# A change to a kernel

A Trainium2 kernel in raw Bass. Each change is traced through the code before it is run; then its result is given, and at the end why.

## The inputs

From the reference program:

~~~python
D_MODEL = 1024
BATCH = 1
SEQ = 1024
DEPTH = 2
N_MIXERS = 2
N_CONV_LAYERS = (DEPTH + N_MIXERS - 1) // N_MIXERS
N_MLA_LAYERS = DEPTH // N_MIXERS
CONV_WIDTH = 3
N_HEADS = 8
Q_LORA_RANK = 384
KV_LORA_RANK = 256
QK_NOPE_DIM = 128
QK_ROPE_DIM = 64
QK_HEAD_DIM = QK_NOPE_DIM + QK_ROPE_DIM
V_HEAD_DIM = 128
LATENT_DIM = Q_LORA_RANK + KV_LORA_RANK + QK_ROPE_DIM
ROPE_THETA = 10000.0
Q_BLOCK = 128
N_GROUPS = 8
EXPERTS_PER_GROUP = 8
N_EXPERTS = N_GROUPS * EXPERTS_PER_GROUP
TOP_K = 2
D_FF_EXPERT = 384
MOE_BLOCK = 128
RMS_EPS = 1e-6
MAX_POS_OFFSET = 1024
kernel_name = 'hybrid_conv_mla_hier_moe_encoder'
_drawn_inputs = setup_inputs
def setup_inputs(seed: int = 0) -> dict:
    key = jax.random.key(seed)
    ks = iter(jax.random.split(key, 32))
    f32 = jnp.float32
    def w(shape, fan_in):
        return jax.random.normal(next(ks), shape, f32) * (fan_in ** -0.5)
    def gain(shape):
        return 1.0 + 0.02 * jax.random.normal(next(ks), shape, f32)
    x = jax.random.normal(next(ks), (BATCH, SEQ, D_MODEL), f32)
    offsets = jax.random.randint(next(ks), (BATCH, 1), 0, MAX_POS_OFFSET, dtype=jnp.int32)
    positions = offsets + jnp.arange(SEQ, dtype=jnp.int32)[None, :]
    nc, nm, L = N_CONV_LAYERS, N_MLA_LAYERS, DEPTH
    return {
        'x': x,
        'positions': positions,
        'conv_norm_w': gain((nc, D_MODEL)),
        'conv_w_in': w((nc, D_MODEL, 3 * D_MODEL), D_MODEL),
        'conv_k': w((nc, CONV_WIDTH, D_MODEL), CONV_WIDTH),
        'conv_w_out': w((nc, D_MODEL, D_MODEL), D_MODEL),
        'mla_norm_w': gain((nm, D_MODEL)),
        'mla_w_down': w((nm, D_MODEL, LATENT_DIM), D_MODEL),
        'mla_q_lat_norm': gain((nm, Q_LORA_RANK)),
        'mla_kv_lat_norm': gain((nm, KV_LORA_RANK)),
        'mla_w_q_up': w((nm, Q_LORA_RANK, N_HEADS * QK_HEAD_DIM), Q_LORA_RANK),
        'mla_w_kv_up': w((nm, KV_LORA_RANK, N_HEADS * (QK_NOPE_DIM + V_HEAD_DIM)), KV_LORA_RANK),
        'mla_q_head_norm': gain((nm, QK_HEAD_DIM)),
        'mla_k_head_norm': gain((nm, QK_HEAD_DIM)),
        'mla_w_out': w((nm, N_HEADS * V_HEAD_DIM, D_MODEL), N_HEADS * V_HEAD_DIM),
        'ffn_norm_w': gain((L, D_MODEL)),
        'router_w_group': w((L, D_MODEL, N_GROUPS), D_MODEL),
        'router_b_group': 0.01 * jax.random.normal(next(ks), (L, N_GROUPS), f32),
        'router_w_expert': w((L, D_MODEL, N_EXPERTS), D_MODEL),
        'router_b_expert': 0.01 * jax.random.normal(next(ks), (L, N_EXPERTS), f32),
        'exp_w_gate': w((L, N_EXPERTS, D_MODEL, D_FF_EXPERT), D_MODEL),
        'exp_w_up': w((L, N_EXPERTS, D_MODEL, D_FF_EXPERT), D_MODEL),
        'exp_w_down': w((L, N_EXPERTS, D_FF_EXPERT, D_MODEL), D_FF_EXPERT),
    }
def setup_inputs(seed=0):
    import zlib
    import numpy as np
    out = dict(_drawn_inputs(seed))
    spreads = {}
    factors = {'mla_norm_w': 8.0,
     'mla_q_lat_norm': 8.0,
     'mla_kv_lat_norm': 8.0,
     'mla_q_head_norm': 8.0,
     'mla_k_head_norm': 8.0,
     'router_b_group': 5.728,
     'router_b_expert': 4.174}
    for name, (base, spread) in spreads.items():
        noise = np.random.default_rng([zlib.crc32(name.encode()), seed]).standard_normal(out[name].shape)
        drawn = base * np.exp(spread * noise) if base else spread * noise
        out[name] = __import__('jax').numpy.asarray(drawn.astype(out[name].dtype))
    for name, factor in factors.items():
        out[name] = (out[name] * factor).astype(out[name].dtype)
    return out
~~~

## The kernel

This version passes the check below. Parts that the changes do not touch are left out, as marked.

~~~python
from contextlib import ExitStack
import numpy as np
import concourse.bass as bass
from concourse import mybir
F32 = mybir.dt.float32
I32 = mybir.dt.int32
BF16 = mybir.dt.bfloat16
F32R = mybir.dt.float32r
ALU = mybir.AluOpType
ACT = mybir.ActivationFunctionType
X = mybir.AxisListType.X
P = 128
D, S = 1024, 1024
KD = D // P
NT = S // P
EPS = 1e-6
BANK = 512
NE, NG, EG = 64, 8, 8
NL = NG + NE
FF = 384
# ... lines 21 to 23 left out
NH, NOPE, ROPE, VD = 8, 128, 64, 128
QD = NOPE + ROPE
QL, KVL = 384, 256
LAT = QL + KVL + ROPE
KQ, KKV = QL // P, KVL // P
HIGH, LOW = 0, 1
PARTS = ((HIGH, HIGH), (HIGH, LOW), (LOW, HIGH))
# ... lines 31 to 49 left out
class Core:
    def __init__(self, nc, ins, out, ctx):
# ... lines 52 to 62 left out
        self.turned = sb("turned", [P, 2, KD, P])
# ... lines 64 to 66 left out
        self.before = sb("before", [P, P], BF16)
# ... lines 68 to 75 left out
        self.rope_gain = sb("rope_gain", [P, 2, ROPE])
# ... lines 77 to 94 left out
        self.both = self.typed("both", at + piece.at[0], [P, NT, NE], BF16)
        piece(NT * NE // 2)
        self.earlier = self.typed("earlier", at + piece.at[0], [P, NT + 1, NE], BF16)
# ... lines 98 to 109 left out
        self.ps = ctx.enter_context(nc.psum_tensor("ps", [P, 8, BANK], F32))
# ... lines 111 to 134 left out
def bc(ap, axis, n):
    a = ap.unsqueeze(axis)
    shape = list(a.shape)
    shape[axis] = n
    return a.broadcast_to(shape)
# ... lines 140 to 149 left out
class Norm:
    def __init__(self, c, sems, which, route, banks, logit_bank=None, split=None):
# ... lines 152 to 154 left out
        def sems(name):
            return named(f"{name}_{which}")
# ... lines 157 to 220 left out
    def dve_evacuate_x(self, dve, t, g):
# ... lines 222 to 225 left out
        dve.tensor_tensor(c.turned[:, t % 2, 4 * g:4 * g + 4, :],
                          c.ps[:, self.banks[g], :].rearrange("p (a b) -> p a b", b=P),
                          bc(c.norm_w[:, self.w, 4 * g:4 * g + 4], 2, P),
                          ALU.mult).then_inc(self.evacuated, 1)
    def dve_evacuate(self, dve, t):
# ... lines 231 to 233 left out
        for g in range(2):
            dve.wait_ge(self.turns, 2 * t + g + 1)
            out = c.hT[:, 4 * g:4 * g + 4, t * P:(t + 1) * P]
            dve.tensor_tensor(out, c.ps[:, self.banks[g], :].rearrange("p (a b) -> p a b", b=P),
                              bc(c.norm_w[:, self.w, 4 * g:4 * g + 4], 2, P),
                              ALU.mult).then_inc(self.evacuated, 1)
    def dve_evacuate_split(self, dve, t):
        c = self.c
        cols = slice(t * P, (t + 1) * P)
        for g in range(2):
            dve.wait_ge(self.turns, 2 * t + g + 1)
            dve.tensor_tensor(self.split[:, 0, 4 * g:4 * g + 4, cols],
                              c.ps[:, self.banks[g], :].rearrange("p (a b) -> p a b", b=P),
                              bc(c.norm_w[:, self.w, 4 * g:4 * g + 4], 2, P), ALU.mult).then_inc(self.high_ready, 1)
        for g in range(2):
            dve.wait_ge(self.high_ready, 2 * t + g + 1)
            for j in range(4):
                k = 4 * g + j
                ins = dve.scalar_tensor_tensor(out=self.split[:, 1, k, cols], in0=c.ps[:, self.banks[g], j * P:(j + 1) * P],
                                               scalar=c.norm_w[:, self.w, k:k + 1], in1=self.split[:, 0, k, cols],
                                               op0=ALU.mult, op1=ALU.subtract)
            ins.then_inc(self.evacuated, 1)
    def pe_route(self, pe, t):
# ... lines 257 to 259 left out
        for k in range(KD):
            if k % 4 == 0:
                pe.wait_ge(self.evacuated, 2 * t + k // 4 + 1)
            ins = pe.matmul(c.ps[:, self.logit_bank, at:at + NL], c.turned[:, t % 2, k, :],
# ... lines 264 to 272 left out
    def dve_route(self, dve, t):
# ... lines 274 to 283 left out
        bias_g, bias_e = bc(c.bias[:, 0:NG], 1, 2), c.bias[:, NG:NL].rearrange("p (g j) -> p g j", j=EG)
# ... lines 285 to 292 left out
        def first_largest(out, values, s, m):
            reduce(m, values, ALU.max)
            tt(s, values, bc(m, 2, EG), ALU.is_equal)
            tt(s, s, bc(c.from_last[:, :], 1, 2), ALU.mult)
            reduce(m, s, ALU.max)
            tt(out, s, bc(m, 2, EG), ALU.is_equal)
# ... lines 299 to 303 left out
        tt(big[0], le, bc(group, 3, EG), ALU.mult, False)
        tt(big[1], bc(group, 3, EG), bc(bias_e, 1, 2), ALU.mult)
        reduce(small[2], big[0].rearrange("p t g j -> p t j g"), ALU.add, False)
        reduce(small[3], big[1].rearrange("p t g j -> p t j g"), ALU.add, False)
        tt(c.exps[:, 0, ts, :], lg, bc(tiny[0], 2, EG), ALU.subtract)
        tt(small[4], small[2], small[3], ALU.add, False)
        reduce(tiny[2], small[2], ALU.max)
        tt(c.exps[:, 1, ts, :], small[2], bc(tiny[2], 2, EG), ALU.subtract, False)
# ... lines 312 to 315 left out
        for k, pick in enumerate((first, second)):
            tt(c.chosen[:, k, ts, :].rearrange("p t (g j) -> p t g j", j=EG), bc(group, 3, EG), bc(pick, 2, NG),
# ... lines 318 to 320 left out
        for k in range(2):
            at = 2 * (k * NT + t)
            tiles = c.round_start[:, at:at + 4].rearrange("p (t a) -> p t a", a=2)[:, :, 0]
            tt(c.coded[:, k, ts, 0, :], c.chosen[:, k, ts, :], bc(tiles, 2, NE), ALU.mult, False)
# ... lines 325 to 334 left out
        self.sems = Sems(c.nc, f"weights{layer}")
# ... lines 336 to 360 left out
class OutProjection:
    def __init__(self, c, sems, norm, dram, yT, w_out, w_high, w_low, y_split, experts, sum_rows=None):
# ... lines 363 to 400 left out
    def low_w(self, eng, h):
        for q in range(2):
            eng.wait_ge(self.w_high_ready, 2 * h + q + 1)
            ks = slice(4 * q, 4 * q + 4)
            eng.tensor_tensor(self.w_low[:, h, ks, :], self.w_out[:, h, ks, :], self.w_high[:, h, ks, :],
                              ALU.subtract).then_inc(self.w_low_ready[h], 1)
# ... lines 407 to 428 left out
    def pool_program(self, pool):
        def low_y(t):
            pool.wait_ge(self.y_high_ready, t)
            pool.tensor_tensor(self.y_split[:, t % 2, LOW], self.yT[:, :, t * P:(t + 1) * P],
                               self.y_split[:, t % 2, HIGH], ALU.subtract).then_inc(self.y_low_ready, 1)
# ... lines 434 to 462 left out
    def pe_program(self, pe, y_ready):
        c = self.c
        def product(t, h):
# ... lines 466 to 475 left out
            else:
                pe.wait_ge(self.y_low_ready, t)
                pe.wait_ge(self.w_low_ready[h], 2)
                for k in range(KD):
                    for a, b in PARTS:
                        w = (self.w_high, self.w_low)[b]
                        last = pe.matmul(bank, self.y_split[:, t % 2, a, k, :], w[:, h, k, :],
                                         start=(k == 0 and a == b), stop=(k == KD - 1 and a == LOW))
# ... lines 484 to 501 left out
def conv_phase(c, experts, places):
    nc, ins = c.nc, c.ins
    sems = Sems(nc, "conv")
# ... lines 505 to 522 left out
    gc = c.turned[:, 0, :, :].rearrange("p k m -> p (k m)").rearrange("p (h m) -> p h m", h=2)
# ... lines 524 to 554 left out
    with nc.Block() as block:
        @block.sync
        def _(sp):
# ... lines 558 to 579 left out
            for layer in range(2):
                for half in range(2):
                    sp.dma_start(c.xw[:, layer, :, half],
                                 ins["ffn_norm_w"][layer].rearrange("(p h j) -> h p j", h=2, j=4)[half]).then_inc(small_loaded, 16)
# ... lines 584 to 597 left out
        def _(pool):
# ... lines 599 to 620 left out
            def low_part(u, j, slot):
                pool.wait_ge(w_high_ready, u + 1)
                pool.tensor_tensor(w_split[:, j, LOW, :, :], w_raw[:, slot, :, :], w_split[:, j, HIGH, :, :],
                                   ALU.subtract).then_inc(w_low_ready, 1)
# ... lines 625 to 700 left out
        def _(dve):
            def low_x(t):
                for g in range(2):
                    dve.wait_ge(x_high_ready, 2 * t + g + 1)
                    for j in range(4):
                        k, cols = 4 * g + j, slice(t * P, (t + 1) * P)
                        last = dve.scalar_tensor_tensor(out=hT_split[:, LOW, k, cols],
                                                        in0=c.ps[:, TURN_BANKS[t][g], j * P:(j + 1) * P],
                                                        scalar=c.norm_w[:, 0, k:k + 1], in1=hT_split[:, HIGH, k, cols],
                                                        op0=ALU.mult, op1=ALU.subtract)
# ... lines 711 to 732 left out
            def conv_tile(ct, i):
                step.at((ct + i) * 3)
                for h in range(HT):
                    n = HT * (ct + i) + h
                    cols = slice(h * BANK, (h + 1) * BANK)
                    dve.wait_ge(products, n + 1)
                    dve.tensor_tensor(gc[:, h, :], c.ps[:, 3 * h + 1, :], rstd_row_2[:, cols],
                                      ALU.mult).then_inc(gc_scaled, 1)
                    dve.tensor_tensor(gb[:, cols], c.ps[:, 3 * h, :], rstd_row[:, cols],
# ... lines 742 to 762 left out
        def _(pe):
# ... lines 764 to 783 left out
            def multiply(ct):
                for h in range(HT):
# ... lines 786 to 790 left out
                    for j in range(3):
                        if h == 0:
                            pe.wait_ge(w_low_ready, 3 * ct + j + 1)
                        for k in range(KD):
# ... lines 795 to 798 left out
                            for a, b in PARTS:
                                last = pe.matmul(c.ps[:, 3 * h + j, :], w_split[:, j, a, k, :],
                                                 hT_split[:, b, k, h * BANK:(h + 1) * BANK],
                                                 start=(k == 0 and a == b), stop=(k == KD - 1 and a == LOW))
# ... lines 803 to 816 left out
class LatentPlaces:
    LOW_AT, HIGH_AT, RING_AT, EARLY_AT = 7296, 7296 + KD * LAT, 7296 + 2 * KD * LAT, 23680
    def __init__(self, c, sems):
# ... lines 820 to 829 left out
        piece = c.carve(c.turned[:, :, :, :].rearrange("p a k m -> p (a k m)"))
        self.lat_gain = c.attn_gain[:, 0:KQ + KKV]
        self.qk_gain = c.attn_gain[:, KQ + KKV:]
        self.rope_gain = c.rope_gain
        self.piece_t = piece
        self.sems = sems
# ... lines 836 to 842 left out
    def load_small(self, sp):
# ... lines 844 to 848 left out
        for i, name in enumerate(("mla_q_head_norm", "mla_k_head_norm")):
            sp.dma_start(self.qk_gain[:, 2 * i:2 * i + 1], ins[name][0, 0:NOPE].rearrange("(p a) -> p a", a=1)).then_inc(loaded, 16)
# ... lines 851 to 859 left out
    def dve_low(self, dve):
        for k in range(KD):
            dve.wait_ge(self.high_ready, k + 1)
            dve.scalar_tensor_tensor(out=self.w_low[:, k, :], in0=self.w_lat[:, k, :],
                                     scalar=self.c.norm_w[:, 2, k:k + 1], in1=self.w_high[:, k, :],
                                     op0=ALU.mult, op1=ALU.subtract).then_inc(self.low_ready, 1)
def moe_phase(c, layer, experts, places=None):
    nc, ins = c.nc, c.ins
    sems = Sems(nc, f"moe{layer}")
    piece, w_gate_up, w_down = experts.piece, experts.gate_up, experts.down
    last = places is None
# ... lines 871 to 887 left out
    chosen, coded, earlier = c.chosen, c.coded, c.earlier
# ... lines 889 to 919 left out
    gate_up_copied = sems("gate_up_copied")
# ... lines 921 to 928 left out
    def done(g):
        return g + 1 + AHEAD
    def free(g):
        return done(g - 2)
# ... lines 933 to 940 left out
    with nc.Block() as block:
        @block.sync
        def _(sp):
# ... lines 944 to 947 left out
            def next_gate_up(g, slot):
                sp.wait_ge(gate_up_products, g + done(0))
# ... lines 950 to 963 left out
        def _(pool):
# ... lines 965 to 978 left out
            def scatter(g, e, slot, n):
                pool.wait_ge(y_copied, g + done(0))
# ... lines 981 to 1016 left out
        def _(act):
            act.activation(c.exps[:, :, :, :], c.exps[:, :, :, :], ACT.Exp).then_inc(exp_out, 1)
            for s in (gate_up_copied, silu_ready, y_copied):
                act.sem_inc(s, AHEAD)
            count = rounds(act)
            def copy_gate_up(g, slot):
                act.wait_ge(gate_up_products, g + done(0))
                act.wait_ge(h_turned, g + free(0))
                act.activation(gate_up[:, slot, :], c.ps[:, 2 + slot, 0:FF], ACT.Copy).then_inc(gate_up_copied, 1)
            def make_silu(g, slot):
                act.wait_ge(h_turned, g + done(0))
                act.wait_ge(hidden_ready, g + free(0))
                turned = c.ps[:, 4 + slot, 0:FF].rearrange("p (j m) -> p j m", m=P)
                act.activation(silu[:, slot, :, :], turned[:, :, 0:RANKS], ACT.Silu).then_inc(silu_ready, 1)
# ... lines 1031 to 1061 left out
        def _(dve):
# ... lines 1063 to 1073 left out
            def find_ranks(r):
                for k in range(2):
                    dve.tensor_tensor(onehot[:, k * NT:(k + 1) * NT, :], bc(rank[:, k, :], 2, P),
                                      bc(c.rank_of_col[:, :, :].rearrange("p a b -> p (a b)"), 1, NT),
                                      ALU.is_equal).then_inc(onehot_ready, 1)
            turn = tiny[:, 13:15, :]
            for k in range(2):
                tt(by_pick[:, k, :, :], c.picked[:, 1 + k, :, :], bc(c.from_last[:, :], 1, NT), ALU.mult)
                red(turn[:, k, :], by_pick[:, k, :, :], ALU.add)
            dve.wait_ge(counted, 1)
            tt(chosen_counts, chosen, bc(tok_counts, 1, 2), ALU.mult)
# ... lines 1085 to 1095 left out
            find_ranks(0)
# ... lines 1097 to 1121 left out
            def code_gates(chain):
                rest = gates[:, :, :]
                for part in range(GATE_PARTS - 1):
                    chain.sync(dve.tensor_copy(rounded[:, part, :, :], rest))
                    chain.sync(dve.tensor_copy(gate_parts[:, part, :, :], rounded[:, part, :, :]))
                    left = gate_rest if part == 0 else gate_parts[:, GATE_PARTS - 1, :, :]
                    chain.sync(dve.tensor_tensor(left, rest, gate_parts[:, part, :, :], ALU.subtract))
                    rest = left
                for k in range(2):
                    coded_k = dve.tensor_tensor(gate_coded[:, k, :, :, :], bc(chosen[:, k, :, :], 2, GATE_PARTS),
                                                bc(gate_parts[:, :, k, :].rearrange("p a t -> p t a"), 3, NE), ALU.mult)
                coded_k.then_inc(gates_coded, 1)
            count = rounds(dve)
            PER_ROUND = 5 + (25 if last else 0)
            def expert_x(g, slot):
                dve.wait_ge(x_turned, g + done(0))
                dve.wait_ge(gate_up_products, g + free(0))
                dve.tensor_tensor(xT[:, slot, :, :, :].rearrange("p j h m -> p (j h) m"),
                                  c.ps[:, slot, :].rearrange("p (a m) -> p a m", m=RANKS),
                                  bc(c.xw[:, layer, :, :].rearrange("p j h -> p (j h)"), 2, RANKS),
                                  ALU.mult).then_inc(xT_ready, 1)
            def expert_h(g, slot):
                dve.wait_ge(silu_ready, g + done(0))
                dve.wait_ge(y_products, g + down_done(-2))
                turned = c.ps[:, 4 + slot, 0:FF].rearrange("p (j m) -> p j m", m=P)
                dve.tensor_tensor(hidden[:, slot, :, :], silu[:, slot, :, :], turned[:, :, RANKS:P],
                                  ALU.mult).then_inc(hidden_ready, 1)
            with dve.Fori(0, count) as r:
                in_round = Chain(dve, round_step)
                in_round.at(r * PER_ROUND)
                code = c.ps[:, IDX_BANK, FF:FF + NE]
                dve.wait_ge(idx_products, r + 1)
                in_round.mark(dve.tensor_scalar(idx_f[:, 0, :], code, 2.0, c.upper_half[:, 0:1], ALU.mult, ALU.add))
                in_round.mark(dve.tensor_scalar(idx_f[:, 1, :], code, 0.5, 1e6, ALU.is_lt, ALU.mult))
                in_round.sync(dve.tensor_scalar(idx_f[:, 2, :], code, float(S) + 0.5, -2.0 * S, ALU.is_gt, ALU.mult))
                in_round.sync(dve.tensor_tensor(idx_f[:, 3, :], idx_f[:, 0, :], idx_f[:, 1, :], ALU.add))
                dve.wait_ge(y_stored, r * NE + AHEAD)
                dve.tensor_tensor(gather_idx[:, :], idx_f[:, 3, :], idx_f[:, 2, :], ALU.add).then_inc(idx_ready, 1)
                if not last:
                    dve.tensor_copy(scatter_idx[:, :], idx_f[:, 3, :]).then_inc(idx_ready, 1)
                in_round.sync(dve.tensor_scalar(rank_all, rank_all, -float(RANKS), None, ALU.add))
                g0 = r * NE
                if last:
                    make_gates(in_round)
                    code_gates(in_round)
# ... lines 1167 to 1173 stand in the diff
                assert in_round.n == PER_ROUND, in_round.n
                with dve.Fori(0, NE // 2 - 1) as pair:
                    e = pair * 2
                    for slot in range(2):
                        expert_x(g0 + e + slot + 1, 1 - slot)
                        expert_h(g0 + e + slot, slot)
# ... lines 1180 to 1185 stand in the diff
        @block.tensor
        def _(pe):
            for s in (x_turned, gate_up_products, h_turned):
                pe.sem_inc(s, AHEAD)
            pe.sem_inc(y_products, DOWN_AHEAD)
            tok = c.ps[:, 0, :]
            pe.matmul(tok, c.before[:, :], c.both[:, :, :].rearrange("p t e -> p (t e)"), start=True, stop=False)
            pe.matmul(tok, c.ones[:, :], earlier[:, 0:NT, :].rearrange("p t e -> p (t e)"),
                      start=False, stop=True).then_inc(counted, 1)
            pe.matmul(c.ps[:, 1, 0:NE], c.ones[:, :], earlier[:, NT, :], start=True, stop=True).then_inc(counted, 1)
            def index_products(r):
                for n in range(2 * NT):
                    if n % NT == 0:
                        pe.wait_ge(onehot_ready, 2 * r + n // NT + 1)
                    for part in range(2):
                        last_ = pe.matmul(c.ps[:, IDX_BANK, FF:FF + NE], onehot[:, n, :],
                                          coded[:, n // NT, n % NT, part, :], start=(n + part == 0),
                                          stop=(n == 2 * NT - 1 and part == 1))
                last_.then_inc(idx_products, 1)
            def spread_gates(r):
                pe.wait_ge(gates_coded, r + 1)
                for n in range(2 * NT):
                    for part in range(GATE_PARTS):
                        last_ = pe.matmul(c.ps[:, IDX_BANK, FF + NE:FF + 2 * NE], onehot[:, n, :],
                                          gate_coded[:, n // NT, n % NT, part, :], start=(n + part == 0),
                                          stop=(n == 2 * NT - 1 and part == GATE_PARTS - 1))
                last_.then_inc(gate_products, 1)
            index_products(0)
            count = rounds(pe)
            pe.wait_ge(cleared, 1)
            def turn_x(g, slot):
                pe.wait_ge(gather_done[slot], g * 8 + (16 - 8 * slot))
                pe.wait_ge(xT_ready, g + free(0))
                rows = gathered[:, slot, :].rearrange("p (m j) -> p j m", j=4)
                for j in range(4):
                    last_ = pe.transpose(c.ps[:, slot, j * P:(j + 1) * P], rows[:, j, :], c.ident[:, :])
                last_.then_inc(x_turned, 1)
            def gate_and_up(g, slot, w_slot):
                pe.wait_ge(xT_ready, g + done(0))
                pe.wait_ge(w_gate_up_loaded[w_slot], g * 8 + (32 - 8 * w_slot))
                pe.wait_ge(gate_up_copied, g + free(0))
                for half in range(2):
                    for j in range(4):
                        for i, row in enumerate((0, RANKS)):
                            last_ = pe.matmul(c.ps[row:row + RANKS, 2 + slot, 0:FF], xT[:, slot, j, half, :],
                                              w_gate_up[w_slot][:, i, (4 * half + j) * FF:(4 * half + j + 1) * FF],
                                              start=(half + j == 0), stop=(half == 1 and j == 3))
                last_.then_inc(gate_up_products, 1)
            def turn_h(g, slot):
                pe.wait_ge(gate_up_copied, g + done(0))
                pe.wait_ge(hidden_ready, g + free(0))
                rows = gate_up[:, slot, :].rearrange("p (m j) -> p j m", j=KF)
                for j in range(KF):
                    last_ = pe.transpose(c.ps[:, 4 + slot, j * P:(j + 1) * P], rows[:, j, :], c.ident[:, :])
                last_.then_inc(h_turned, 1)
            def down(g, slot, w_slot):
                pe.wait_ge(hidden_ready, g + done(0))
                pe.wait_ge(w_down_loaded[w_slot], g * 4 + (16 - 4 * w_slot))
                pe.wait_ge(y_copied, g + free(0))
                for j in range(KF):
                    for half in range(2):
                        last_ = pe.matmul(c.ps[half * RANKS:(half + 1) * RANKS, 6 + slot, :], hidden[:, slot, j, :],
                                          w_down[w_slot][:, j, half * BANK:(half + 1) * BANK],
                                          start=(j == 0), stop=(j == KF - 1))
                last_.then_inc(y_products, 1)
            with pe.Fori(0, count) as r:
                g0 = r * NE
                def expert(g, n):
                    gate_and_up(g, n % 2, n % GU_SLOTS)
                    turn_x(g + 1, (n + 1) % 2)
                    down(g - 1, (n - 1) % 2, (n - 1) % DOWN_SLOTS)
                    turn_h(g, n % 2)
                turn_x(g0, 0)
                gate_and_up(g0, 0, 0)
                turn_x(g0 + 1, 1)
# ... lines 1261 to 1267 stand in the diff
                        expert(g0 + turn * GU_SLOTS + n, n)
                for e in range(NE - GU_SLOTS + 1, NE - 1):
                    expert(g0 + e, e)
                if last:
                    down(g0 + NE - 2, 0, DOWN_SLOTS - 2)
                    gate_and_up(g0 + NE - 1, 1, GU_SLOTS - 1)
                else:
                    gate_and_up(g0 + NE - 1, 1, GU_SLOTS - 1)
# ... lines 1276 to 1281 stand in the diff
    nc, ins = c.nc, c.ins
    sems = Sems(nc, "mla")
    piece = c.carve(c.whole_arena)
    latT = piece(KQ + KKV, S)
    w_q = piece(2, KQ, QD)
    w_kv = piece(2, KKV, NOPE + VD)
    heads_at = (KQ + KKV) * S + 2 * (KQ * QD + KKV * (NOPE + VD))
    K_SETS = 3
    k_split = c.typed("k_split", heads_at, [P, 2, K_SETS, S], F32R)
    q_split = c.typed("q_split", heads_at + 2 * K_SETS * S, [P, 2, 2, S], F32R)
    v_at = heads_at + (2 * K_SETS + 4) * S
    V_RING = 3 * NT
    v_split = c.typed("v_split", v_at, [P, V_RING, 2, VD], F32R)
    V_FIRST = 12
    raw_early = c.whole_arena[:, v_at + 20 * 2 * VD:v_at + 20 * 2 * VD + 2 * (QD + NOPE + VD)].rearrange(
        "p (i m) -> p i m", i=2)
    assert places.RING_AT + 2 * D == v_at + V_FIRST * 2 * VD
    assert v_at + 20 * 2 * VD + 2 * (QD + NOPE + VD) <= places.EARLY_AT
    probsT = c.typed("probsT", v_at + 2 * V_RING * VD, [P, 2, NT, 2 * P], F32R)
    piece = c.carve(c.whole_arena[:, v_at + 2 * V_RING * VD + 4 * NT * P:])
    piece_t, rope_gain = places.piece_t, places.rope_gain
    lat_gain, qk_gain = places.lat_gain, places.qk_gain
    rows_words = c.rows[:, :, :].rearrange("p a d -> p (a d)")
    rows_early = rows_words.rearrange("p (i j m) -> p i j m", i=NT, j=4)
    piece_r = c.carve(rows_words[:, 2 * D:])
    k_rope = piece_t(NT, ROPE)
    cos_q = piece_t(NT, ROPE)
    sin_q = piece_t(NT, ROPE)
    q_k_rows = piece_r(2, 4, P)
    raw = piece_r(2, QD + NOPE + VD)
    junk = (piece_t(QD + NOPE), c.logits[:, :, :].rearrange("p t n -> p (t n)")[:, 0:QD + NOPE])
    rot = piece(4, ROPE)
    head_sumsq = piece_t(2, 2)
    head_sum2 = piece_t(2, 2)
    head_var = piece_t(2, 2)
    head_rstd = piece_t(2, 2)
    k_rope_sumsq = piece_t(NT, 2)
    row_max = piece_t(2, 2)
    minus_max = piece_t(2, 1)
    row_sum = piece_t(2, 1)
    row_rec = piece_t(2, 1)
# ... lines 1323 to 1328 left out
    k_raw = early_piece(NT, ROPE)
    pos_f = early_piece(NT)
    inv_freq = early_piece(ROPE // 2)
    angle = early_piece(NT, ROPE // 2)
    turns_ = early_piece(NT, ROPE // 2)
    sine = early_piece(NT, ROPE // 2)
    cosine = early_piece(NT, ROPE // 2)
    k_tmp = early_piece(NT, ROPE)
    k_tmp2 = early_piece(NT, ROPE)
    hT_split, w_lat_high, w_lat_low = places.hT_split, places.w_high, places.w_low
    w_out = c.arena[:, 0:KD * D].rearrange("p (h k d) -> p h k d", h=2, k=KD)
    w_out_high = c.typed("mla_w_out_high", KD * D, [P, 2, KD, BANK], F32R)
    w_out_low = c.typed("mla_w_out_low", 2 * KD * D, [P, 2, KD, BANK], F32R)
    y_split = c.typed("mla_y_split", 0, [P, 2, 2, KD, P], F32R)
    probs = c.rows
    oT = c.hT
    HR = ROPE // 2
    SCALE = float(QD) ** -0.5
    head_w_loaded = [sems(f"head_w_loaded{i}") for i in range(2)]
    router_loaded = sems("router_loaded")
    freq_set = sems("freq_set")
    trig_step = sems("trig_step")
    sin_in = sems("sin_in")
    sin_out = sems("sin_out")
    pair_added = sems("pair_added")
    x_added = sems("x_added_lat")
    x_turned = sems("x_turned")
    x_high_ready = sems("x_high_ready")
    x_low_ready = sems("x_low_ready")
    x_squares = sems("x_squares")
    x_var_ready = sems("x_var_ready")
    lat_products = sems("lat_products")
    lat_squares = sems("lat_squares")
    lat_step = sems("lat_step")
    lat_var_ready = sems("lat_var_ready")
    lat_rstd_ready = sems("lat_rstd_ready")
    lat_scaled = sems("lat_scaled")
    lat_turned = sems("lat_turned")
    latT_ready = sems("latT_ready")
    k_rope_ready = sems("k_rope_ready")
    up_products = sems("up_products")
    raw_copied = sems("raw_copied")
    head_squares = sems("head_squares")
    head_step = sems("head_step")
    head_var_ready = sems("head_var_ready")
    head_rstd_ready = sems("head_rstd_ready")
    rot_step = sems("rot_step")
    rows_ready = sems("rows_ready")
    v_copied = sems("v_copied")
    rows_scaled = sems("rows_scaled")
    rope_scaled = sems("rope_scaled")
# ... lines 1380 to 1385 stand in the diff
    max_found = sems("max_found")
    bias_ready = sems("bias_ready")
    exps = sems("exps")
    rec_ready = sems("rec_ready")
    probs_ready = sems("probs_ready")
    probs_turned = [sems(f"probs_turned{g}") for g in range(2)]
    p_high_ready = [sems(f"p_high_ready{g}") for g in range(2)]
    p_low_ready = [sems(f"p_low_ready{g}") for g in range(2)]
    half_products = sems("half_products")
    pair_products = sems("pair_products")
    pair_copied = sems("pair_copied")
    norm = Norm(c, sems, 3, True, (5, 6), logit_bank=7)
    out_projection = OutProjection(c, sems, norm, ins["mla_w_out"][0], oT, w_out, w_out_high, w_out_low, y_split,
                                   experts, sum_rows=c.out[0])
    freqs = (10000.0 ** (-np.arange(0, ROPE, 2) / ROPE)).astype(np.float32)
    TWO_PI = 2 * np.pi
    PI_A = float(np.float32(6.28125))
    PI_B = float(np.float32(np.round((TWO_PI - PI_A) * 2**22) / 2**22))
    PI_C = float(np.float32(TWO_PI - PI_A - PI_B))
    ROUND = 1.5 * 2.0**23
    PI_MAX = float(np.nextafter(np.float32(np.pi), np.float32(0)))
    LAST = NH - 1
    X_BANKS = (4, 7)
    TRIG_AT = 1
    LAT_BANK, EARLY_BANK = 5, 6
    EARLY_QK_BANKS = (7, 4)
    def q_k_place(p):
        return rows_early[:, p, :, :] if p < NT else q_k_rows[:, p % 2, :, :]
    def raw_place(p):
        return (raw_early if p < NT else raw)[:, p % 2, :]
    def up_bank(p):
        return EARLY_BANK if p < AHEAD_UP else 4
    def v_place(p):
        return (p + V_FIRST) % V_RING
    PROB_BANKS = (5, 6)
    TILES = NH * NT
    AHEAD_UP, AHEAD_TURN = NT + 1, NT
    with nc.Block() as block:
        @block.sync
        def _(sp):
# ... lines 1426 to 1447 left out
        def _(pool):
# ... lines 1449 to 1451 left out
            for i in (1, 3):
                pool.memset(qk_gain[:, i:i + 1], 1.0).then_inc(freq_set, 1)
# ... lines 1454 to 1456 left out
            def head_tile(p):
# ... lines 1458 to 1472 left out
                pool.tensor_scalar(k_rot.rearrange("p (a m) -> p a m", a=2), bc(k_rope[:, i, :], 1, 2),
# ... lines 1474 to 1480 left out
                pool.tensor_tensor(v_split[:, v_place(p), LOW, :], value, high, ALU.subtract).then_inc(v_copied, 1)
# ... lines 1482 to 1489 left out
        def _(act):
# ... lines 1491 to 1508 left out
            def scale_lat(t):
# ... lines 1510 to 1515 left out
                act.activation(c.ps[:, b, KVL + ROPE:KVL + 2 * ROPE], c.ps[:, b, KVL:KVL + ROPE], ACT.Square,
                               scale=lat_rstd[:, t, 2:3], accum_out=k_rope_sumsq[:, t, 1:2])
                act.activation(k_raw[:, t, :], c.ps[:, b, KVL:KVL + ROPE], ACT.Copy,
# ... lines 1519 to 1532 left out
            def high_early(p):
                cols = slice(p * P, (p + 1) * P)
                turned = c.ps[:, EARLY_QK_BANKS[p % 2], :].rearrange("p (j m) -> p j m", m=P)
                act.wait_ge(qk_turned, p + 1)
                act.activation(q_split[:, HIGH, :, cols], turned[:, 0:2, :], ACT.Copy).then_inc(qk_high_ready, 1)
                for j in range(2):
                    last = act.activation(k_split[:, 0, j, cols], turned[:, 2 + j, :], ACT.Copy,
                                          scale=qk_gain[:, 2 + j:3 + j])
                last.then_inc(qk_high_ready, 1)
# ... lines 1542 to 1607 left out
        def _(dve):
            trig = Chain(dve, trig_step)
            def angles():
# ... lines 1611 to 1613 left out
                trig.sync(dve.tensor_tensor(angle, bc(pos_f, 2, HR), bc(inv_freq, 1, NT), ALU.mult))
# ... lines 1615 to 1633 left out
            def low_x(t):
                for g in range(2):
                    dve.wait_ge(x_high_ready, 2 * t + g + 1)
                    ks = slice(4 * g, 4 * g + 4)
                    dve.tensor_tensor(hT_split[:, t % 2, LOW, ks, :],
                                      c.ps[:, X_BANKS[g], :].rearrange("p (a m) -> p a m", m=P),
                                      hT_split[:, t % 2, HIGH, ks, :], ALU.subtract).then_inc(x_low_ready, 1)
# ... lines 1641 to 1655 left out
            def finish_lat(t, g):
                k0, n = ((0, KQ), (KQ, KKV))[g]
                dve.wait_ge(lat_turned, 2 * t + g + 1)
                dve.tensor_tensor(latT[:, k0:k0 + n, t * P:(t + 1) * P],
                                  c.ps[:, LAT_BANK, 0:n * P].rearrange("p (a m) -> p a m", m=P),
                                  bc(lat_gain[:, k0:k0 + n], 2, P), ALU.mult).then_inc(latT_ready, 1)
            def tables(cos_w, sin_w, gain):
                g = rope_gain[:, gain, :]
                for half in range(2):
                    a, b = half * HR, (half + 1) * HR
                    o = (1 - half) * HR
                    trig.mark(dve.tensor_tensor(cos_w[:, :, a:b], cosine, bc(g[:, a:b], 1, NT), ALU.mult))
                    trig.mark(dve.scalar_tensor_tensor(out=sin_w[:, :, a:b], in0=sine, scalar=(-1.0, 1.0)[half],
                                                       in1=bc(g[:, o:o + HR], 1, NT), op0=ALU.mult, op1=ALU.mult))
# ... lines 1670 to 1685 left out
            def rotate(p):
# ... lines 1687 to 1691 left out
                dve.tensor_tensor(rot[:, 0, 0:HR], rope_in[:, HR:], sin_q[:, i, 0:HR], ALU.mult).then_inc(rot_step, 1)
                dve.tensor_tensor(rot[:, 0, HR:], rope_in[:, 0:HR], sin_q[:, i, HR:], ALU.mult).then_inc(rot_step, 1)
                dve.tensor_tensor(rot[:, 1, :], rope_in, cos_q[:, i, :], ALU.mult).then_inc(rot_step, 1)
                dve.wait_ge(rot_step, 3 * p + 3)
                dve.tensor_tensor(q_k_place(p)[:, 1, :].rearrange("p (a m) -> p a m", a=2), bc(rot[:, 0, :], 1, 2),
                                  bc(rot[:, 1, :], 1, 2), ALU.add).then_inc(rows_ready, 1)
                dve.wait_ge(rows_ready, p + 1)
            combine(0)
            low_x(0)
            combine(1)
            x_var(0)
            for t in range(NT):
                if t >= 2:
                    finish_lat(t - 2, 0)
                if t >= 1:
                    find_lat_var(t - 1)
                if t + 2 < NT:
                    combine(t + 2)
                if t >= 2:
                    finish_lat(t - 2, 1)
                if t + 1 < NT:
                    low_x(t + 1)
                    x_var(t + 1)
                if t == 0:
                    angles()
                    reduce_angles()
                    sine_inputs()
                if t == 2:
                    dve.wait_ge(sin_out, 2)
                    tables(cos_q, sin_q, 0)
                    tables(k_tmp, k_tmp2, 1)
                    dve.tensor_tensor(qk_gain[:, 2:3], qk_gain[:, 2:3], qk_gain[:, 0:1], ALU.mult).then_inc(gain_joined, 1)
                    trig.sync()
                if t >= 2:
                    rope_of_keys(t - 2, t - 1)
                    find_var(t - 2)
                if t >= 3:
                    rotate(t - 3)
            def split_qk(p, bank):
                par, cols = p // NT % 2, slice(p % NT * P, (p % NT + 1) * P)
# ... lines 1732 to 1746 stand in the diff
                    dve.wait_ge(scores, 2 * s + half + 1)
                    dve.tensor_reduce(row_max[:, slot, half:half + 1], c.ps[:, 2 * slot + half, :],
                                      X, ALU.max).then_inc(max_found, 1)
                dve.wait_ge(max_found, 2 * s + 2)
                dve.tensor_scalar(minus_max[:, slot, :], row_max[:, slot, 0:1], row_max[:, slot, 1:2], -SCALE,
                                  ALU.max, ALU.mult).then_inc(bias_ready, 1)
            def low_probs(s, g):
                dve.wait_ge(p_high_ready[g], s + 1)
                out = slice((s % 2) * P, (s % 2 + 1) * P)
                dve.tensor_tensor(probsT[:, LOW, 4 * g:4 * g + 4, out],
                                  c.ps[:, PROB_BANKS[g], :].rearrange("p (a m) -> p a m", m=P),
                                  probsT[:, HIGH, 4 * g:4 * g + 4, out], ALU.subtract).then_inc(p_low_ready[g], 1)
            def invert(s):
                dve.wait_ge(exps, s + 1)
                dve.reciprocal(row_rec[:, s % 2, :], row_sum[:, s % 2, :]).then_inc(rec_ready, 1)
            dve.wait_ge(gain_joined, 1)
            def split_early(p):
                cols = slice(p * P, (p + 1) * P)
# ... lines 1765 to 1775 stand in the diff
            rotate(NT - 3)
            rope_of_keys(NT - 2, NT - 1)
            split_early(0)
            find_var(NT - 2)
            finish_lat(NT - 1, 0)
            finish_lat(NT - 1, 1)
            split_early(1)
            rope_of_keys(NT - 1, NT)
            split_early(2)
            rotate(NT - 2)
            find_var(NT - 1)
            split_early(3)
            split_early(4)
            rotate(NT - 1)
            for p in range(5, NT):
                split_early(p)
            find_var(NT)
            for s in range(TILES):
                find_max(s)
                if s % 2 == 1:
                    if s + AHEAD_TURN < TILES:
                        rotate(s + AHEAD_TURN)
                    invert(s)
                    low_probs(s - 1, 0)
                    low_probs(s - 1, 1)
                else:
                    if s > 0:
                        low_probs(s - 1, 0)
                    if s + AHEAD_TURN < TILES:
                        rotate(s + AHEAD_TURN)
                    if s > 0:
                        low_probs(s - 1, 1)
                    invert(s)
                if s + AHEAD_TURN < TILES:
                    split_qk(s + AHEAD_TURN, 5)
                if s + AHEAD_UP < TILES:
                    find_var(s + AHEAD_UP)
            for g in range(2):
                low_probs(TILES - 1, g)
            dve.wait_ge(router_loaded, 16 * 4)
            out_projection.dve_program(dve)
        @block.tensor
        def _(pe):
# ... lines 1819 to 1835 left out
            def latents(t, part):
                m0, m1 = ((0, QL), (QL, LAT))[part]
                bank = 2 * (t % 2) + part
                for k in range(KD):
                    if part == 0 and k % 4 == 0:
                        pe.wait_ge(x_low_ready, 2 * t + k // 4 + 1)
                    for a, b in PARTS:
                        w = (w_lat_high, w_lat_low)[b]
                        last = pe.matmul(c.ps[:, bank, 0:m1 - m0], hT_split[:, t % 2, a, k, :], w[:, k, m0:m1],
                                         start=(k == 0 and a == b), stop=(k == KD - 1 and a == LOW))
# ... lines 1846 to 1850 left out
                    pe.wait_ge(head_w_loaded[slot], 32 * (h // 2 + 1))
                if p < NT:
                    pe.wait_ge(latT_ready, 2 * p + 2)
                bank = c.ps[:, up_bank(p), :]
                lat_cols = slice(i * P, (i + 1) * P)
                for k in range(KQ):
                    pe.matmul(bank[:, 0:QD], latT[:, k, lat_cols], w_q[:, slot, k, :],
                              start=(k == 0), stop=(k == KQ - 1))
                for k in range(KKV):
                    last = pe.matmul(bank[:, QD:QD + NOPE + VD], latT[:, KQ + k, lat_cols], w_kv[:, slot, k, :],
                                     start=(k == 0), stop=(k == KKV - 1))
                last.then_inc(up_products, 1)
            def turn_qk(p, bank):
                pe.wait_ge(rows_ready, p + 1)
                pe.wait_ge(rows_scaled, p + 1)
                for j in range(4):
                    last = pe.transpose(c.ps[:, bank, j * P:(j + 1) * P], q_k_place(p)[:, j, :], c.ident[:, :])
                last.then_inc(qk_turned, 1)
            def turn_early(p):
                if p == 0:
                    pe.wait_ge(x_low_ready, 2 * NT)
                wait(pe, qkT_ready, p - 1)
                turn_qk(p, EARLY_QK_BANKS[p % 2])
            turn_x(0)
            for t in range(NT):
                wait(pe, lat_scaled, 3 * (t - 1))
                latents(t, 0)
                if t >= 2:
                    turn_latents(t - 2, 1)
                if t + 1 < NT:
                    turn_x(t + 1)
                else:
                    turn_early(0)
                    turn_early(1)
                if t >= 2:
                    up(t - 2)
                latents(t, 1)
                if t >= 1:
                    turn_latents(t - 1, 0)
            def score(s):
# ... lines 1891 to 1899 stand in the diff
                        pe.matmul(out, q_split[:, a, 0, q], k_split[:, h % 2, 2 * b, keys], start=(n == 0), stop=False)
                    for a in (HIGH, LOW):
                        last = pe.matmul(out, q_split[:, a, 1, q], k_split[:, h % 2, 1, keys],
                                         start=False, stop=(a == LOW))
                    last.then_inc(scores, 1)
            def turn_probs(s, turned):
                pe.wait_ge(probs_ready, s + 1)
                pe.wait_ge(qkT_ready, turned)
                for g in range(2):
                    wait(pe, p_low_ready[g], s)
                    for j in range(4):
                        kt = 4 * g + j
                        last = pe.transpose(c.ps[:, PROB_BANKS[g], j * P:(j + 1) * P],
                                            probs[:, s % 2, kt * P:(kt + 1) * P], c.ident[:, :])
                    last.then_inc(probs_turned[g], 1)
            def weigh(q, part):
                if part == 0:
                    pe.wait_ge(v_copied, NT * (q // 4 + 1))
                    wait(pe, pair_copied, q)
                pe.wait_ge(p_low_ready[part], 2 * q + 2)
                for kt in range(4 * part, 4 * part + 4):
                    for a, b in PARTS:
                        last = pe.matmul(c.ps[:, 7, 0:2 * P], v_split[:, v_place(q // 4 * NT + kt), a, :], probsT[:, b, kt, :],
                                         start=(kt == 0 and a == b), stop=(kt == NT - 1 and a == LOW))
                last.then_inc((half_products, pair_products)[part], 1)
            turn_latents(NT - 2, 1)
            up(NT - 2)
            turn_latents(NT - 1, 0)
            turn_early(2)
            turn_latents(NT - 1, 1)
            up(NT - 1)
            for p in range(3, 6):
                turn_early(p)
            up(NT)
            turn_early(6)
            turn_early(7)
            for s in range(TILES):
                score(s)
                if s % 2 == 1 and s > 1:
                    weigh(s // 2 - 1, 1)
# ... lines 1940 to 1983 left out
~~~

## The check

Each version is built for the chip and then run in the instruction-level simulator with its race detector on. The run must end, and the outputs must be finite and agree with the reference within bounds. A version can fail by a data race, a semaphore race, a deadlock, NaN or inf, wrong values, a read of memory that it has not written, or a refusal by the build. The simulator fills memory that was never written with NaN and refuses most reads of bytes that still belong to an earlier tile.

## Change 1, to the kernel above

~~~diff
--- before.py
+++ after.py
@@ -1167,7 +1167,6 @@
                     expert_x(g0, 0)
                     dve.wait_ge(gate_products, r + 1)
                     dve.tensor_copy(gate_cols, c.ps[:, IDX_BANK, FF + NE:FF + 2 * NE]).then_inc(gate_cols_ready, 1)
-                    find_ranks(r + 1)
                 else:
                     find_ranks(r + 1)
                     expert_x(g0, 0)
@@ -1180,6 +1179,8 @@
                 expert_x(g0 + NE - 1, 1)
                 expert_h(g0 + NE - 2, 0)
                 expert_h(g0 + NE - 1, 1)
+                if last:
+                    find_ranks(r + 1)
             if not last:
                 make_gates(step)
                 places.dve_low(dve)
@@ -1261,7 +1262,8 @@
                 pe.wait_ge(gate_up_copied, g0 + free(1))
                 if last:
                     spread_gates(r)
-                index_products(r + 1)
+                else:
+                    index_products(r + 1)
                 turn_h(g0, 0)
                 with pe.Fori(0, NE // GU_SLOTS - 1) as turn:
                     for n in range(1, GU_SLOTS + 1):
@@ -1276,6 +1278,9 @@
                     down(g0 + NE - 2, 0, DOWN_SLOTS - 2)
                 turn_h(g0 + NE - 1, 1)
                 down(g0 + NE - 1, 1, DOWN_SLOTS - 1)
+                if last:
+                    pe.wait_ge(gate_up_copied, g0 + done(NE - 1))
+                    index_products(r + 1)
     sems.all += experts.sems.all
     sems.clear()
 def attention_phase(c, experts, places):
@@ -1380,6 +1385,7 @@
     v_high_ready = sems("v_high_ready")
     gain_joined = sems("gain_joined")
     qk_turned = sems("qk_turned")
+    keysT_ready = sems("keysT_ready")
     qkT_ready = sems("qkT_ready")
     qk_high_ready = sems("qk_high_ready")
     scores = sems("scores")
@@ -1732,15 +1738,15 @@
                 turned = c.ps[:, bank, :].rearrange("p (j m) -> p j m", m=P)
                 dve.wait_ge(qk_turned, p + 1)
                 q_high, k_high = q_split[:, HIGH, :, cols], k_split[:, par, 0:2, cols]
+                dve.tensor_tensor(k_high, turned[:, 2:4, :], bc(qk_gain[:, 2:4], 2, P), ALU.mult).then_inc(qk_high_ready, 1)
                 dve.tensor_copy(q_high, turned[:, 0:2, :]).then_inc(qk_high_ready, 1)
-                dve.tensor_tensor(k_high, turned[:, 2:4, :], bc(qk_gain[:, 2:4], 2, P), ALU.mult).then_inc(qk_high_ready, 1)
                 dve.wait_ge(qk_high_ready, 2 * p + 1)
-                dve.tensor_tensor(q_split[:, LOW, :, cols], turned[:, 0:2, :], q_high, ALU.subtract)
-                dve.wait_ge(qk_high_ready, 2 * p + 2)
                 dve.scalar_tensor_tensor(out=k_split[:, par, 2, cols], in0=turned[:, 2, :], scalar=qk_gain[:, 2:3],
                                          in1=k_high[:, 0, :], op0=ALU.mult, op1=ALU.subtract)
                 below = k_high[ROPE:P, 1, :]
-                dve.tensor_tensor(below, turned[ROPE:P, 3, :], below, ALU.subtract).then_inc(qkT_ready, 1)
+                dve.tensor_tensor(below, turned[ROPE:P, 3, :], below, ALU.subtract).then_inc(keysT_ready, 1)
+                dve.wait_ge(qk_high_ready, 2 * p + 2)
+                dve.tensor_tensor(q_split[:, LOW, :, cols], turned[:, 0:2, :], q_high, ALU.subtract).then_inc(qkT_ready, 1)
             def find_max(s):
                 slot = s % 2
                 for half in range(2):
@@ -1765,11 +1771,11 @@
                 turned = c.ps[:, EARLY_QK_BANKS[p % 2], :].rearrange("p (j m) -> p j m", m=P)
                 q_high, k_high = q_split[:, HIGH, :, cols], k_split[:, 0, 0:2, cols]
                 dve.wait_ge(qk_high_ready, 2 * p + 2)
-                dve.tensor_tensor(q_split[:, LOW, :, cols], turned[:, 0:2, :], q_high, ALU.subtract)
                 dve.scalar_tensor_tensor(out=k_split[:, 0, 2, cols], in0=turned[:, 2, :], scalar=qk_gain[:, 2:3],
                                          in1=k_high[:, 0, :], op0=ALU.mult, op1=ALU.subtract)
                 below = k_high[ROPE:P, 1, :]
-                dve.tensor_tensor(below, turned[ROPE:P, 3, :], below, ALU.subtract).then_inc(qkT_ready, 1)
+                dve.tensor_tensor(below, turned[ROPE:P, 3, :], below, ALU.subtract).then_inc(keysT_ready, 1)
+                dve.tensor_tensor(q_split[:, LOW, :, cols], turned[:, 0:2, :], q_high, ALU.subtract).then_inc(qkT_ready, 1)
             finish_lat(NT - 2, 0)
             find_lat_var(NT - 1)
             finish_lat(NT - 2, 1)
@@ -1891,9 +1897,10 @@
                 h, slot = s // NT, s % 2
                 wait(pe, exps, s - 1)
                 q = slice(s % NT * P, (s % NT + 1) * P)
+                pe.wait_ge(qkT_ready, s + 1 if s else NT)
                 for half in range(2):
                     if s % NT == 0:
-                        pe.wait_ge(qkT_ready, s + 4 * (half + 1))
+                        pe.wait_ge(keysT_ready, s + 4 * (half + 1))
                     keys = slice(half * BANK, (half + 1) * BANK)
                     out = c.ps[:, 2 * slot + half, :]
                     for n, (a, b) in enumerate(PARTS):
~~~

### Trace

1. Hunks in order.
 - DVE, MoE `last` branch: `find_ranks(r + 1)` leaves the place after the `gate_cols` copy (`onehot`, `onehot_ready`).
 - DVE, end of the round: `find_ranks(r + 1)` under `if last`.
 - PE: `index_products(r + 1)` stays at the start only for `not last`.
 - PE, end of the round, `last`: wait on `gate_up_copied`, then `index_products(r + 1)` (`IDX_BANK`, `idx_products`).
 - New semaphore `keysT_ready`.
 - `split_qk`: key high part before query high part; key low parts increment `keysT_ready`; query low part is last and increments `qkT_ready`.
 - `split_early`: the same order of low parts.
 - `score`: a wait on `qkT_ready` for every tile, and `keysT_ready` for the halves at a head start.

2. MoE counts. `find_ranks(0)` brings `onehot_ready` to 2. In round 0 the DVE adds 2 at the end, giving 4. PE `index_products(1)` waits for `2 * 1 + 0 + 1` = 3 and then 4. In round 5 the values before the move are 12, and after it 14; PE waits for 13 and 14. `idx_products` is 1 before round 0 and 2 after it; the DVE in round 1 waits for `r + 1` = 2. The final round makes one extra product that nobody reads, with matching increments and waits. `find_ranks` uses no chain step, so `assert in_round.n == PER_ROUND` is untouched.

3. Can the new PE order deadlock? At the end of the round PE needs `onehot_ready`, which follows `expert_h(g0 + NE - 1, 1)` on the DVE. That waits for `silu_ready`, which follows `h_turned` from `turn_h(g0 + NE - 1, 1)`, already issued by PE. It also waits for `y_products` of an expert two earlier, issued as well. The wait `gate_up_copied >= g0 + done(NE - 1)` is g0 + 64 + AHEAD, the count after expert 63's copy, and `turn_h` of that expert already waited for the same count. There is no cycle. Next round, the DVE waits for `idx_products` before any gather, and PE has issued that product before `turn_x`.

4. Is `onehot` overwritten while PE reads it? The readers in round r are `index_products(r)`, closed by `dve.wait_ge(idx_products, r + 1)`, and `spread_gates(r)`, closed by `dve.wait_ge(gate_products, r + 1)`. Both waits precede the moved writes. In the other direction, `spread_gates(r + 1)` needs the one-hots of round r + 1, and these are what the end of round r leaves. `rank_all` was reduced once this round by the `-float(RANKS)` instruction, whose `sync` comes earlier; its next reduction follows the wait on `idx_products`. `find_ranks` therefore sees the same ranks as before.

5. Does the index product collide in PSUM? It writes columns 384 to 447 of `IDX_BANK`. The definition of `IDX_BANK` is left out. The old guard `gate_up_copied >= g0 + free(1)` fits bank 3, gate/up slot 1.
 - If it is bank 3, its last reader is the ACT copy of expert 63, closed by the new wait, with the even slots' copies also counted.
 - If it is a turned bank, its readers are the ACT Silu and DVE `expert_h`; the DVE waits for `silu_ready` and runs `expert_h` before `find_ranks`, so `onehot_ready` closes both.
 The `start` matmul clears `has_written` over the bank, as the Trainium skill's PSUM page says, but no accumulation group is open there: PE finished each earlier group in order. Data bytes are left alone. The next matmuls into that bank are `spread_gates(r + 1)`, which waits for `gates_coded`; the DVE reaches that only after its `sync`ed reads of `code`.

6. The old index product stood between the `gate_cols` read and the next gate/up matmul into slot 1. Was it the only guard of that read? The DVE copies columns 448 to 511, then later issues `expert_x(g0 + 1, 1)`. PE `gate_and_up(g0 + 1, 1, ...)` begins with `pe.wait_ge(xT_ready, g + done(0))`, counting that expert. The skill's PSUM page states that VectorE's queue is strict FIFO, and the Vector page states that the next op does not start until the pipe is drained, with an exception for ops that are not held. The next product waits on an increment of an op behind the copy, with `expert_x(g0 + 1)` reading a whole 512-column bank and running well after a 64-column read. The removed wait on `onehot_ready` had the same form of guard. The slot 1 matmul remains behind the copy.

7. `split_qk`, p = 8. `qk_high_ready` stands at 16. Key high makes 17, query high 18. The wait `2 * p + 1` = 17 is met by the key write, so both key low operations read a finished `k_high`; the in-place `below` reads `k_high[ROPE:P, 1]`, complete at 17. The wait for 18 covers `q_high` before the query low part. Swapping the writes together with the waits is consistent. For p < 8 ACT makes query high first, but `split_early` waits for `2 * p + 2`, covering both. ACT's increments are all consumed by `split_early(7)` before the DVE adds its first, so the two producers do not mix.

8. The operands are those of the old instructions; only order and increment targets change. PSUM is one tensor input of each, and no GpSimd access is added. The new semaphore costs one more; the total cannot be formed from the printed lines. Its name is unique among the printed `sems(...)` names.

9. `score`, keys and queries.
 - s = 0: `qkT_ready >= 8`, then `keysT_ready` 4 and 8; all met by the eight `split_early` calls.
 - s = 8: query tile 8 needs `qkT_ready >= 9`. The halves need key tiles 8 to 11 and 12 to 15, hence `keysT_ready` 12 and 16.
 - s = 9: `qkT_ready >= 10`; the keys were already awaited at s = 8.
 - s = 63: `qkT_ready >= 64`, made by `split_qk(63)` in DVE step 55.
 Query tile 15's low part can still be running during score(8), but it is read only by score(15), which waits for 16. The last `split_qk` before score(8), p = 15, is in DVE step 7, after `find_max(7)`; it does not need score(8). The old wait also required that completion, so there is no new cycle.

10. Are `q_split` and `k_split` overwritten early? Tile p = s + 8 reuses query columns of tile s, after `find_max(s)` waited for both scores of s. Keys of p = 16 go to parity 0 after `find_max(8)`, when head 0's last score 7 is complete. Both orders hold.

11. Which PSUM users relied on the old stronger wait? At s = 0 the early banks 7 and 4 pass to `weigh` and later `up`; `qkT_ready >= NT` now follows the last reader, because the query low part is the last operation. `turn_early` waits for `p - 1`, two tiles back in the same bank, and that count also follows both key reads. At s = 8 the old wait for 16 also covered bank 5's last read. Now 16 may not have been reached at that point, yet `turn_probs` has its own `pe.wait_ge(qkT_ready, turned)` before writing bank 5. At s = 9 to 15 the old `score` had no wait at all, so bank 5 reuse there rested on that wait alone. The caller's value of `turned` is left out.

12. No fault was found. The riskiest new access is the end-of-round index product over a bank just used by an expert; it is closed by `pe.wait_ge(gate_up_copied, g0 + done(NE - 1))` together with `onehot_ready` from the moved `find_ranks`. Second is score(8) with queries only partly ready, closed by `pe.wait_ge(qkT_ready, s + 1 if s else NT)`. What is left open is the unseen value of `turned` and the semaphore total. The forecast is a pass.

Verdict before the run: it passes the check (chance of passing: 89 in 100).

### Result

The version passed the check.

## Why change 1 passed

A near version failed with a data race:

~~~text
PsumBankConflict: PSUM bank conflict (core 0): PE WRITE(ps) and the earlier DVE READ(ps) both use PSUM bank 4, partitions 0-31, and nothing orders them: the earlier instruction is DVE instruction #726 and engine PE is only synchronized with DVE instructions through #725.
Prior Instruction I-6586 : DVE TensorTensor out=[dt.float32r@q_split_3808_set+2944:[[4096, 128], [1024, 2], [1, 128]]] in=[dt.float32@ps_set+2048:[[4096, 128], [1, 256]], dt.float32r@q_split_3808_set+896:[[4096, 128], [1024, 2], [1, 128]]] op=AluOpType.subtract  update:S[mla_qkT_ready]++1
[cut]
~~~

From that version to this one:

~~~diff
--- before.py
+++ after.py
@@ -1898,5 +1898,5 @@
                 wait(pe, exps, s - 1)
                 q = slice(s % NT * P, (s % NT + 1) * P)
-                pe.wait_ge(qkT_ready, s + 1)
+                pe.wait_ge(qkT_ready, s + 1 if s else NT)
                 for half in range(2):
                     if s % NT == 0:
~~~

The easiest place to break was the PSUM handover at the first score. `split_early(7)` reads bank 4 (`EARLY_QK_BANKS[p % 2]` with p = 7). Its key low part raises `keysT_ready` to 8, and only afterwards does its query low part read the bank and raise `qkT_ready` to 8. So `keysT_ready >= 8` does not cover that last read.

The near version waited for `s + 1` = 1 at s = 0. Its message names exactly this read: `ps_set+2048` is bank 4 (4 × 512), `q_split` column 896 is 7 × 128, and the instruction updates `mla_qkT_ready`. PE was synchronized through #725, likely the key operation just before #726. The PE writer is not named; it is likely the first `up` of p = 9, since `up_bank(p)` gives bank 4 from `AHEAD_UP` = 9. That call is in left-out lines.

`pe.wait_ge(qkT_ready, s + 1 if s else NT)` asks for 8 before score 0, so every early query read is finished first. Before the change, the s = 0 wait at the second half reached 8 on a semaphore raised by the last read. The rule comes from the message and agrees with the skill's PSUM page: two engines using one bank and quadrant must be ordered.

On a chip. No chip run of this version is shown, and a pass in the simulator leaves that open.

The trace in hindsight. The forecast was right. Step 11 decided it: `qkT_ready >= NT` follows the last reader of banks 7 and 4. The near version's race on bank 4 confirms that reasoning.

Step 11 also says "the old `score` had no wait at all". That is false: `wait(pe, exps, s - 1)` stood there; for s = 9 to 15 only a `qkT_ready` wait was absent.

Step 12 put the index product first and illustrated the `qkT_ready` line with score(8), where it gives 9; the near run broke at the case s = 0, where it gives 8.

Steps 5 and 11 rested on the unseen `IDX_BANK` and `turned`. The pass settles for the checker the doubts about both and about the semaphore total.

To carry over. When one completion semaphore is split in two and operations are reordered, find which semaphore now follows the last read of each PSUM bank, and check that the bank's next writer waits for that one, especially where one phase hands the bank to another.
